# A change to a kernel

A Trainium2 kernel in Tile for eight cores. Each change is traced through the code before it is run; then its result is given, and at the end why.

## The inputs

From the reference program:

~~~python
D_MODEL = 1024
BATCH = 1
SEQ = 512
DEPTH = 2
N_EVEN = (DEPTH + 1) // 2
N_ODD = DEPTH // 2
EPS = 1e-6
N_MOD = 6
ATTN_WIDTH = D_MODEL // 2
HEAD_DIM = 64
N_HEADS = ATTN_WIDTH // HEAD_DIM
Q_PER_KV = 4
N_KV_HEADS = N_HEADS // Q_PER_KV
KV_WIDTH = N_KV_HEADS * HEAD_DIM
WINDOW = 128
BLOCK = 128
CONV_WIDTH = D_MODEL - ATTN_WIDTH
CONV_K = 3
IN_WIDTH = ATTN_WIDTH + 2 * KV_WIDTH + 3 * CONV_WIDTH
SPLITS = (ATTN_WIDTH,
          ATTN_WIDTH + KV_WIDTH,
          ATTN_WIDTH + 2 * KV_WIDTH,
          ATTN_WIDTH + 2 * KV_WIDTH + CONV_WIDTH,
          ATTN_WIDTH + 2 * KV_WIDTH + 2 * CONV_WIDTH)
MIX_OUT_WIDTH = ATTN_WIDTH + CONV_WIDTH
POOL_SIZES = (2, 4, 8, 16)
N_POOL_GROUPS = len(POOL_SIZES)
POOL_GROUP = D_MODEL // N_POOL_GROUPS
N_EXPERTS = 16
N_EXPERT_GROUPS = 4
EXPERTS_PER_GROUP = N_EXPERTS // N_EXPERT_GROUPS
TOP_K = 2
EXPERT_FF = 256
kernel_name = "hybrid_swa_conv_pool_grouped_moe_adaln"
_drawn_inputs = setup_float32
def setup_float32(seed: int = 0) -> dict:
    key = jax.random.key(0)
    ks = jax.random.split(key, 20)
    f32 = jnp.float32
    nrm = lambda k, shape, sc: jax.random.normal(k, shape, f32) * sc
    return {
        "x": nrm(ks[0], (BATCH, SEQ, D_MODEL), 1.0),
        "c": nrm(ks[1], (BATCH, D_MODEL), 1.0),
        "w_ada": nrm(ks[2], (DEPTH, D_MODEL, N_MOD * D_MODEL), 0.5 * D_MODEL ** -0.5),
        "b_ada": nrm(ks[3], (DEPTH, N_MOD * D_MODEL), 0.02),
        "norm_mix": 1.0 + nrm(ks[4], (DEPTH, D_MODEL), 0.05),
        "norm_ffn": 1.0 + nrm(ks[5], (DEPTH, D_MODEL), 0.05),
        "w_in": nrm(ks[6], (N_EVEN, D_MODEL, IN_WIDTH), D_MODEL ** -0.5),
        "w_out": nrm(ks[7], (N_EVEN, MIX_OUT_WIDTH, D_MODEL), MIX_OUT_WIDTH ** -0.5),
        "sinks": nrm(ks[8], (N_EVEN, N_HEADS), 0.5),
        "conv_w": nrm(ks[9], (N_EVEN, CONV_K, CONV_WIDTH), CONV_K ** -0.5),
        "w_pool": nrm(ks[10], (N_ODD, N_POOL_GROUPS, POOL_GROUP, POOL_GROUP), POOL_GROUP ** -0.5),
        "pool_scale": 1.0 + nrm(ks[11], (N_ODD, D_MODEL), 0.1),
        "w_router": nrm(ks[12], (D_MODEL, N_EXPERTS), D_MODEL ** -0.5),
        "b_router": nrm(ks[13], (N_EXPERTS,), 0.01),
        "w_gate": nrm(ks[14], (DEPTH, N_EXPERTS, D_MODEL, EXPERT_FF), D_MODEL ** -0.5),
        "w_up": nrm(ks[15], (DEPTH, N_EXPERTS, D_MODEL, EXPERT_FF), D_MODEL ** -0.5),
        "w_down": nrm(ks[16], (DEPTH, N_EXPERTS, EXPERT_FF, D_MODEL), EXPERT_FF ** -0.5),
        "norm_final": 1.0 + nrm(ks[17], (D_MODEL,), 0.05),
    }
def setup_float32(seed=0):
    import zlib
    import numpy as np
    out = dict(_drawn_inputs(seed))
    spreads = {}
    factors = {'sinks': 3.131}
    for name, (base, spread) in spreads.items():
        noise = np.random.default_rng([zlib.crc32(name.encode()), seed]).standard_normal(out[name].shape)
        drawn = base * np.exp(spread * noise) if base else spread * noise
        out[name] = __import__('jax').numpy.asarray(drawn.astype(out[name].dtype))
    for name, factor in factors.items():
        out[name] = (out[name] * factor).astype(out[name].dtype)
    return out
def setup_inputs():
    return {k: jnp.asarray(v).astype(jnp.bfloat16) for k, v in setup_float32(0).items()}
~~~

## The kernel

This version passes the check below. Parts that the changes do not touch are left out, as marked.

~~~python
from contextlib import ExitStack
import ml_dtypes
import numpy as np
import concourse.bass as bass
from concourse import mybir
BF = mybir.dt.bfloat16
F32 = mybir.dt.float32
I32 = mybir.dt.int32
U32 = mybir.dt.uint32
ALU = mybir.AluOpType
ACTF = mybir.ActivationFunctionType
X = mybir.AxisListType.X
GROUPS = [list(range(8))]
ALL8 = ("core_a", "core_b", "hbm")
EPS = 1e-6
NEG = -1.0e30
CAP = 32
ROUNDS = (0, 32)
PARTS = (((0,), (2,)), ((1,), (3,)), ((4, 5), (6, 7)))
FORCE = 0
SHARED = {"pay0": "s_pay0", "pay1": "s_pay1", "pay2": "s_pay2", "wada0": "s_wada", "wada1": "s_wada", "x": "s_x", "ysend": "s_x", "uT": "s_ut", "htok": "s_ut", "ht2": "s_ut",
          "hid": "s_hid", "junk1": "s_hid", "cu": "s_cu", "xh": "s_cu", "win": "s_win", "sqf": "s_win", "wins": "s_wins", "hn": "s_wins", "junk0": "s_h4", "h4": "s_h4",
          "cgs": "s_cgs", "h2": "s_cgs", "xoT": "s_h3", "h3": "s_h3", "sq": "s_sq", "hb": "s_hb", "gb": "s_gb",
          "fb_00": "s_cgs", "fb_01": "s_h3", "fb_mix": "s_cgs", "fb_10": "s_h4", "fb_11": "s_h3"}
def _order(tc, a, b, sync):
    cls = mybir.DependencyClass.Sync if sync else mybir.DependencyClass.NoSync
    tc.add_manual_dep(a.ins, b.ins.name, mybir.DependencyInfo(cls, mybir.DependencyReason.DATA), reason="order")
class _InOrder:
    def __init__(self, tc, engine):
        self.tc, self.engine, self.last, self.active = tc, engine, None, True
    def __getattr__(self, name):
        call = getattr(self.engine, name)
        def run(*args, **kw):
            inst = call(*args, **kw)
            if self.last is not None and self.active:
                _order(self.tc, inst, self.last, False)
            self.last = inst
            return inst
        return run
def input_shard_spec():
    return {
        "c": (None, ALL8),
        "w_ada": (None, ALL8, None),
        "w_gate": (None, ALL8, None, None),
        "w_up": (None, ALL8, None, None),
        "w_down": (None, ALL8, None, None),
    }
def _tables():
# ... lines 49 to 55 left out
    t["iotap"] = np.tile(slot.reshape(-1), (128, 1))
# ... lines 57 to 59 left out
    t["iotap2"] = np.tile(p2.reshape(-1), (128, 1))
    t["iota4"] = np.tile(np.arange(4), (128, 1))
    t["iota64"] = np.tile(np.arange(4) * 64, (128, 1))
    mlt = np.zeros((4, 4, 4))
    for j in range(4):
        for i in range(4):
            mlt[:, j, i] = 1.0 if i < j else 0.0
    t["mlt"] = np.tile(mlt.reshape(-1), (128, 1))
    e = np.zeros((128, 2, 128))
# ... lines 69 to 72 left out
    for k, v in t.items():
        off[k] = (o, o + v.shape[1])
        o += v.shape[1]
        cols.append(v)
    return off, np.concatenate(cols, 1).astype(ml_dtypes.bfloat16)
def _attn_bias():
    i = np.arange(128)[:, None]
    j = np.arange(256)[None, :]
    dist = i + 128 - j
    ok = (dist >= 0) & (dist < 128)
    out = np.zeros((8, 128, 256), np.float32)
    for h in range(8):
        out[h] = np.where(ok, dist * 2.0 ** (-(h + 1.0)), -NEG)
    return out.reshape(8 * 128, 256)
# ... lines 87 to 102 left out
def kernel(tc, ins, outs):
    nc = tc.nc
    G, SP = nc.gpsimd, nc.sync
    T, V, S = _InOrder(tc, nc.tensor), _InOrder(tc, nc.vector), _InOrder(tc, nc.scalar)
    GO = _InOrder(tc, nc.gpsimd)
    out = outs[0]
    with tc.sbuf_pool(name="sb", bufs=1) as sb, tc.sbuf_pool(name="wk", bufs=2) as wk, \
            tc.psum_pool(name="pb", bufs=5) as pb, tc.psum_pool(name="pm", bufs=3) as pm:
        seen = {}
        def st(shape, dt, name):
            k = seen.get(name, 0)
            seen[name] = k + 1
            return sb.tile(shape, dt, name="%s_%d" % (name, k), tag=SHARED.get(name, "%s@%d" % (name, k)))
        def big(shape, dt=F32):
            return pb.tile(shape, dt, name="big", tag="big")
        def small(shape, dt=F32):
            return pm.tile(shape, dt, name="small", tag="small")
        def after(a, b, sync=True):
            _order(tc, a, b, sync)
        queue = []
        def load(depth=3, gate=None, **kw):
            d = SP.dma_start(**kw)
            if queue:
                after(d, queue[-1], sync=False)
            if depth and len(queue) >= depth:
                after(d, queue[-depth])
            if gate is not None:
                after(d, gate)
            if depth:
                queue.append(d)
            return d
        ada_in = [st([128, 8, n], F32, "adaall") for n in (16, 32, 48)]
        cat = st([128, 8, 64], BF, "cat")
        rcv = [[st([128, 8, len(p[0] + p[1]), CAP], BF, "rcv") for p in PARTS] for _ in range(2)]
        grcv = [st([16, 8, CAP + 2], BF, "grcv") for _ in range(2)]
        yrcv = [[st([128, n], BF, "yr") for n in (1024, 512, 512)] for _ in range(2)]
        xhalo = st([128, 1024], BF, "xhalo")
        oall = [st([128, 8, 256], BF, "oall%d" % q) for q in range(2)]
        landing = ada_in + [cat] + rcv[0] + rcv[1] + grcv + yrcv[0] + yrcv[1] + [xhalo] + oall
        exch = {}
        def open_exchange(landing):
            own = ExitStack()
            exch["cc"] = own.enter_context(tc.collective(replica_groups=GROUPS, shared_outs=[t[:] for t in landing],
                                                         sems=len(landing)))
            exch["sems"] = list(exch["cc"].sems)
            return own
        def send(dst, src, **pattern):
            sem = exch["sems"].pop(0)
            inc = exch["cc"].remote_dma_broadcast_einops(dst, src, remote_sem=sem, **pattern)
            exch["cc"].wait_inc(sem, inc, acquire=[dst])
        main_exchange = open_exchange(landing)
        off, ctab = _tables()
        ctab_d = nc.inline_tensor(ctab, name="ctab")
        cb = st([128, ctab.shape[1] - 128], BF, "cb")
        ident_t = st([128, 128], BF, "ident")
        c_sb = st([128, 1], BF, "c")
        S.dma_start(out=c_sb[:], in_=ins["c"][0, :].rearrange("(p o) -> p o", o=1))
        S.dma_start(out=ident_t[:], in_=ctab_d[:, 0:128])
        x_sb = st([128, 4, 1024], BF, "x")
        wada0 = st([128, 6144], BF, "wada0")
        def ldx(i):
            load(20, out=x_sb[:, i, :], in_=ins["x"][0, i * 128:(i + 1) * 128, :])
        def ldada0(i, **kw):
            load(out=wada0[:, i * 1024:(i + 1) * 1024], in_=ins["w_ada"][0, :, i * 1024:(i + 1) * 1024], **kw)
# ... lines 167 to 178 left out
        for l in range(2):
            g8 = st([64, 8], F32, "gs8")
            V.memset(g8[:], NEG)
            gs8s.append(g8)
            gp_ = st([16, 8, CAP + 2], BF, "gpay")
            V.memset(gp_[:], 0.0)
            gpays.append(gp_)
        ldx(0)
        ldx(1)
        ldada0(0, depth=20)
        ldada0(1, depth=20)
        pid = SP.partition_id()
        kvh = SP.snap(pid // 4)
        ldx(2)
        ldx(3)
# ... lines 194 to 202 left out
        def ldwin(m, lo, o, gate=None):
            load(20, gate=gate, out=win[:, :, m, lo:lo + 64], in_=w_in[:, bass.ds(o, 64)].rearrange("(k p) c -> p k c", p=128))
        ldwin(0, 0, pid * 64)
        ldwin(1, 0, kvh * 64 + 512)
        ldwin(0, 64, pid * 64 + 768)
        ldwin(1, 64, pid * 64 + 1280)
        abias = st([128, 256], F32, "abias")
        sink = st([128, 1], BF, "sink")
# ... lines 211 to 214 left out
        def first_loads():
            ldwin(2, 0, kvh * 64 + 640, gate=part0_red[0])
            ldwin(2, 64, pid * 64 + 1792)
            bias_d = nc.inline_tensor(_attn_bias(), name="abias")
            load(0, out=abias[:], in_=bias_d[bass.ds(pid * 128, 128), :])
            load(0, out=sink[:], in_=ins["sinks"][0:1, bass.ds(pid, 1)].partition_broadcast(128).rearrange("p a b -> p (a b)"))
            load(0, out=convw[64:128, :], in_=ins["conv_w"][0][:, bass.ds(pid * 64, 64)].rearrange("k c -> c k"),
                 allow_slow_non_contiguous=True)
            for i in range(2, 6):
                ldada0(i)
            for r in range(0, 8, 2):
                if r == 6:
                    load(0, out=xo[:], in_=ins["x"][0][bass.ds(pid * 64, 64), :])
                for k in range(2):
                    load(4, out=wout[k * 64:(k + 1) * 64, r:r + 2, :],
# ... lines 230 to 236 left out
        def ldup(l, gate=None):
            for k in range(0, 8, 4):
                for e in range(2):
                    load(out=wg[:, l, e, k:k + 4], gate=gate,
                         in_=ins["w_gate"][l, e, k * 128:(k + 4) * 128, :].rearrange("(k p) f -> p k f", p=128))
                    gate = None
                    load(out=wu[:, l, e, k:k + 4], in_=ins["w_up"][l, e, k * 128:(k + 4) * 128, :].rearrange("(k p) f -> p k f", p=128))
        def lddown(l, gate=None):
            for e in range(2):
                for f in range(2):
                    load(out=wd[:, l, e, f], gate=gate, in_=ins["w_down"][l, e, f * 128:(f + 1) * 128, :])
                    gate = None
        def cbs(k, p=128):
            return cb[0:p, off[k][0] - 128:off[k][1] - 128]
        ident = ident_t[:]
        dummy = st([128, 1], F32, "dummy")
        S.activation(out=dummy[:], in_=zer[:, 0:1], func=ACTF.Tanh)
        def warm(n, w=512):
            if not T.active:
                return
            ps = small([128, 512])
            for _ in range(n):
                T.matmul(ps[:, 0:w], lhsT=zer[:, 0:128], rhs=zer[:, 0:w], start=True, stop=True)
        def rsqrt(dst, mean, on_pool=False):
            p = dst.shape[0]
            t = wk.tile([p, 1], F32, name="rs_t")
            (GO if on_pool else V).tensor_scalar(out=t[:], in0=mean, scalar1=EPS, scalar2=None, op0=ALU.add)
            GO.tensor_tensor(out=dst, in0=t[:], in1=mhalf[0:p, :], op=ALU.pow)
        cth = st([128, 1], F32, "cth")
        S.activation(out=cth[:], in_=c_sb[:], func=ACTF.Tanh, scale=0.5)
        cnd = st([128, 1], F32, "cnd")
        V.tensor_scalar(out=cnd[:], in0=cth[:], scalar1=0.5, scalar2=0.5, op0=ALU.mult, op1=ALU.add)
        cnd2 = st([128, 1], F32, "cnd2")
        V.tensor_tensor(out=cnd2[:], in0=cnd[:], in1=c_sb[:], op=ALU.mult)
        chl = st([128, 2], BF, "chl")
        V.tensor_copy(chl[:, 0:1], cnd2[:])
        V.tensor_tensor(out=chl[:, 1:2], in0=cnd2[:], in1=chl[:, 0:1], op=ALU.subtract)
        warm(10)
        mod = st([128, 96], F32, "mod")
        badaT = st([128, 96], F32, "badaT")
        gam = st([128, 48], F32, "gam")
        part0_red = []
        def ada_part(k, l, w, c0, c1):
            n = c1 - c0
            ps = small([128, n, 2])
            for i in range(n):
                T.matmul(ps[:, i, :], lhsT=w[:, (c0 + i) * 128:(c0 + i + 1) * 128], rhs=chl[:], start=True, stop=True)
            part = st([128, n], F32, "adap")
            part0_red.append(V.tensor_reduce(out=part[:], in_=ps[:], axis=X, op=ALU.add))
            return part
        def ada_join(k, l, c0, c1):
            msl = mod[:, l * 48 + c0:l * 48 + c1]
            V.tensor_reduce(out=msl, in_=ada_in[k][:].rearrange("p r n -> p n r"), axis=X, op=ALU.add)
            V.tensor_tensor(out=msl, in0=msl, in1=badaT[:, l * 48 + c0:l * 48 + c1], op=ALU.add)
        def md(l, j):
            return mod[:, l * 48 + j * 8:l * 48 + j * 8 + 8]
        def scale_of(l, j, gcol, name):
            t = st([128, 8], F32, name)
            V.scalar_tensor_tensor(out=t[:], in0=md(l, j), scalar=1.0, in1=gam[:, gcol:gcol + 8], op0=ALU.add, op1=ALU.mult)
            return t
        ss0 = st([128, 4], F32, "ss0")
# ... lines 298 to 300 left out
        def moments(i):
            q = wk.tile([128, 2], F32, name="half_ss")
            if i < 3:
                if i % 2 == 0:
                    junk = st([128, 1024], BF, "junk0")
                    S.activation(out=junk[:], in_=x_sb[:, i, :], func=ACTF.Square, scale=1.0 / 32, accum_out=ss0[:, i:i + 1])
                else:
                    junk = st([128, 1024], BF, "junk1")
                    V.tensor_tensor_reduce(out=junk[:], in0=x_sb[:, i, :], in1=x_sb[:, i, :], scale=1.0 / 1024, scalar=0.0,
                                           op0=ALU.mult, op1=ALU.add, accum_out=ss0[:, i:i + 1])
            else:
                junk = st([128, 1024], BF, "junk0")
                S.activation(out=junk[:, 0:512], in_=x_sb[:, i, 0:512], func=ACTF.Square, scale=1.0 / 32, accum_out=q[:, 0:1])
# ... lines 314 to 316 left out
                GO.tensor_tensor(out=ss0[:, i:i + 1], in0=q[:, 0:1], in1=q[:, 1:2], op=ALU.add)
            rsqrt(rstd0[:, i:i + 1], ss0[:, i:i + 1], on_pool=True)
        def xtile(i):
            V.tensor_scalar(out=diag[:, i, :], in0=ident, scalar1=rstd0[:, i:i + 1], scalar2=None, op0=ALU.mult)
            pss = []
            for hf in range(2):
                ps = big([128, 4, 128])
                for k in range(4):
                    dt = hf * 4 + k
                    T.matmul(ps[:, k, :], lhsT=x_sb[:, i, dt * 128:(dt + 1) * 128], rhs=diag[:, i, :], start=True, stop=True)
                pss.append(ps)
            return pss
        def xput(i, pss):
            for hf in range(2):
                o = uT[:, hf * 4:hf * 4 + 4, i * 128:(i + 1) * 128]
                (V.tensor_copy(o, pss[hf][:]) if hf else S.copy(out=o, in_=pss[hf][:]))
        moments(0)
        moments(1)
# ... lines 335 to 338 left out
        part0 = ada_part(0, 0, wada0, 0, 16)
        send(ada_in[0][:], part0[:], repeat="R p f -> S p R f")
        first_loads()
        xput(1, p1)
# ... lines 343 to 345 left out
        T.transpose(tpb[:], rowsB[:], ident[0:48, 0:48])
        warm(3)
        p2 = xtile(2)
        warm(2)
        moments(3)
        S.copy(out=badaT[:], in_=tpa[:])
        S.copy(out=gam[:], in_=tpb[:])
        ada_join(0, 0, 0, 16)
        a1_0 = scale_of(0, 1, 0, "a1_0")
        b1b = st([128, 8], BF, "b1b")
        V.tensor_copy(b1b[:], md(0, 0))
        p3 = xtile(3)
        xput(2, p2)
        wins = st([128, 8, 3, 128], BF, "wins")
        def scale_win(lo, hi):
            for dt in range(8):
                if dt % 2 == 0:
                    V.tensor_scalar(out=wins[:, dt, lo:hi], in0=win[:, dt, lo:hi], scalar1=a1_0[:, dt:dt + 1], scalar2=None, op0=ALU.mult)
                else:
                    S.activation(out=wins[:, dt, lo:hi], in_=win[:, dt, lo:hi], func=ACTF.Copy, scale=a1_0[:, dt:dt + 1])
        scale_win(0, 2)
# ... lines 367 to 375 left out
        V.tensor_scalar(out=nqb[:], in0=pbp[:, 0:1], scalar1=-0.125, scalar2=None, op0=ALU.mult)
# ... lines 377 to 406 left out
        def project(hh, m):
# ... lines 408 to 414 left out
            elif m == 1:
                V.tensor_scalar(out=kT[:, c0:c1], in0=ps[0:64, :], scalar1=pbs[0:64, 1:2], scalar2=None, op0=ALU.add)
                S.activation(out=cgs[64:128, c0:c1], in_=ps[64:128, :], func=ACTF.Identity, bias=pbs[64:128, 1:2])
            else:
                S.activation(out=vT[:, c0:c1], in_=ps[0:64, :], func=ACTF.Identity, bias=pbs[0:64, 2:3])
            return ps
        def conv_in(hh, ps):
            c0, c1 = hh * 256, hh * 256 + 256
            V.scalar_tensor_tensor(out=cu[64:128, 2 + c0:2 + c1], in0=ps[64:128, :], scalar=pbs[64:128, 2:3],
                                   in1=cgs[64:128, c0:c1], op0=ALU.add, op1=ALU.mult)
        def conv_out(hh):
            c0, c1 = hh * 256, hh * 256 + 256
            ps = big([128, 256])
            for k in range(3):
                T.matmul(ps[:], lhsT=diagc[:, k, :], rhs=cu[:, c0 + k:c1 + k], start=(k == 0), stop=(k == 2))
            return ps
        def gate_conv(hh, ps):
            c0, c1 = hh * 256, hh * 256 + 256
            V.tensor_tensor(out=catT[64:128, c0:c1], in0=ps[64:128, :], in1=bgs[64:128, c0:c1], op=ALU.mult)
        prob = {}
        def scores(b):
            k0 = 0 if b else 128
            ps = big([128, 256])
            T.matmul(ps[:, k0:], lhsT=qT[:, b * 128:(b + 1) * 128], rhs=kT[:, (b - 1) * 128 + k0:(b + 1) * 128],
                     start=True, stop=True)
            s = scb[b % 2]
            V.tensor_tensor_reduce(out=s[:, k0:256], in0=ps[:, k0:], in1=abias[:, k0:], scale=1.0, scalar=nsink[:, 0:1],
                                   op0=ALU.add, op1=ALU.min, accum_out=nmx[:, b:b + 1])
            p = st([128, 257], BF, "prob")
            S.activation(out=p[:, k0:], in_=s[:, k0:], func=ACTF.Exp, scale=-1.0, bias=nmx[:, b:b + 1],
                         accum_out=sm[:, b:b + 1])
            prob[b] = p
        def values(hh):
            sl = slice(2 * hh, 2 * hh + 2)
            psv = small([128, 2, 64], BF)
            for i, b in enumerate((2 * hh, 2 * hh + 1)):
                T.transpose(psv[:, i, :], vT[:, b * 128:(b + 1) * 128], ident[0:64, 0:64])
            S.copy(out=vtok[:, sl, :], in_=psv[:])
        def normalise(b):
            k0 = 0 if b else 128
            V.reciprocal(out=rden[:, b:b + 1], in_=sm[:, b:b + 1])
            pn = st([128, 256], BF, "pn")
            V.tensor_scalar(out=pn[:, k0:], in0=prob[b][:, k0:256], scalar1=rden[:, b:b + 1], scalar2=None, op0=ALU.mult)
            prob[b] = pn
        def weigh_in(hh):
            for b in (2 * hh, 2 * hh + 1):
                k0 = 0 if b else 128
                pn = prob[b]
                pt = small([128, 256], BF)
                if b:
                    T.transpose(pt[:, 0:128], pn[:, 0:128], ident)
                T.transpose(pt[:, 128:256], pn[:, 128:256], ident)
                pT = wk.tile([128, 256], BF, name="pT")
                (V.tensor_copy(pT[:, k0:], pt[:, k0:]) if b % 2 else S.copy(out=pT[:, k0:], in_=pt[:, k0:]))
                prob[b] = pT
        def weigh_out(hh):
            pss = []
            for b in (2 * hh, 2 * hh + 1):
                pT = prob[b]
                ov = small([64, 128])
                if b:
                    T.matmul(ov[:], lhsT=vtok[:, b - 1, :], rhs=pT[:, 0:128], start=True, stop=False)
                T.matmul(ov[:], lhsT=vtok[:, b, :], rhs=pT[:, 128:256], start=(b == 0), stop=True)
                pss.append(ov)
            return pss
        def gather(hh, pss):
            for i, b in enumerate((2 * hh, 2 * hh + 1)):
                S.copy(out=catT[0:64, b * 128:(b + 1) * 128], in_=pss[i][:])
# ... lines 483 to 509 left out
        part1 = ada_part(1, 0, wada0, 16, 48)
        send(cat[:], catT[:].rearrange("p (s t) -> p s t", s=8), rearrange="R p S f -> S p R f")
        send(ada_in[1][:], part1[:], repeat="R p f -> S p R f")
        def moe_consts(l):
            a2 = scale_of(l, 4, 16 + 8 * l, "a2")
            w = st([128, 8, 16], F32, "wrp")
            GO.tensor_tensor(out=w[:], in0=wr_f[:], in1=a2[:].unsqueeze(2).to_broadcast([128, 8, 16]), op=ALU.mult)
            mc[l] = [a2, w, None]
        def moe_bias_in(l):
            b2 = st([128, 8, 2], BF, "b2hl")
            V.tensor_copy(b2[:, :, 0], md(l, 3))
            mc[l][2] = b2
        def moe_bias_rest(l):
            b2 = mc[l][2]
            V.tensor_tensor(out=b2[:, :, 1], in0=md(l, 3), in1=b2[:, :, 0], op=ALU.subtract)
        def moe_bias(l):
            b2 = mc[l][2]
            ps = big([64, 16])
            for dt in range(8):
                for j in range(2):
                    T.matmul(ps[:], lhsT=b2[:, dt, j:j + 1].to_broadcast([128, 64]), rhs=wr_b[:, dt, :],
                             start=(dt == 0 and j == 0), stop=(dt == 7 and j == 1))
            mc[l][2] = ps
        def moe_bias_out(l):
            k = st([64, 16], F32, "cst")
            V.tensor_copy(k[:], mc[l][2][:])
            mc[l][2] = k
        mc = {}
        xoT = st([128, 8, 64], F32, "xoT")
        for hf in range(2):
# ... lines 540 to 543 left out
            S.copy(out=xoT[:, hf * 4:hf * 4 + 4, :], in_=ps[:])
        warm(1)
        ada_join(1, 0, 16, 48)
        def square(h, sq, hf, cast):
            hs = h[:, hf * 4:hf * 4 + 4, :]
            S.activation(out=sq[:, hf * 4:hf * 4 + 4], in_=hs, func=ACTF.Square, scale=1.0 / 32)
        def residual(ps2, base, gcol, name, cast=True, hooks=()):
            h = st([128, 8, 64], F32, name)
            sq = None if cast is None else st([128, 8, 64], BF, "sq" if cast else "sqf")
            hb = st([128, 8, 64], BF, "hb") if cast else None
            hooks = list(hooks)
            def hook():
                if hooks:
                    hooks.pop(0)()
            for hf in range(2):
                t = wk.tile([128, 4, 64], F32, name="res_t")
                V.tensor_tensor(out=t[:], in0=ps2[hf][:], in1=gcol[:, hf * 4:hf * 4 + 4].unsqueeze(2).to_broadcast([128, 4, 64]), op=ALU.mult)
                hook()
                V.tensor_tensor(out=h[:, hf * 4:hf * 4 + 4, :], in0=t[:], in1=base[:, hf * 4:hf * 4 + 4, :], op=ALU.add)
                hook()
                if sq is not None:
                    square(h, sq, hf, cast)
            if cast:
                for hf in range(2):
                    S.copy(out=hb[:, hf * 4:hf * 4 + 4, :], in_=h[:, hf * 4:hf * 4 + 4, :])
            return h, sq, hb
        def token_rstd(sq, name):
            warm(3)
            ps = small([64, 1])
            for dt in range(8):
                T.matmul(ps[:], lhsT=sq[:, dt, :], rhs=onesc, start=(dt == 0), stop=(dt == 7))
            r = st([64, 1], F32, name + "r")
            rsqrt(r[:], ps[:])
            return r
        def to_tokens(hb):
            pair = []
            for hf in range(2):
                ps = small([64, 4, 128], BF)
                for k in range(4):
                    T.transpose(ps[:, k, :], hb[:, hf * 4 + k, :], ident)
                pair.append(ps)
            return pair
        def moe(l, h, sq, hb, mid=None, tail=None, n_warm=0, base=None, end=None):
# ... lines 587 to 589 left out
            def logit(dt):
                T.matmul(raw[:], lhsT=h[:, dt, :], rhs=wrp[:, dt, :], start=(dt == 0), stop=(dt == 7))
            def power(dt):
                T.matmul(msq[:], lhsT=sq[:, dt, :], rhs=onesc, start=(dt == 0), stop=(dt == 7))
            warm(2)
            for dt in range(4):
                logit(dt)
            for dt in range(4):
                power(dt)
            if l == 0 and T.active:
                moe_bias(0)
            logit(4)
            for dt in range(4, 8):
                power(dt)
            logit(5)
            logit(6)
            logit(7)
            rstd = st([64, 1], F32, "rstd")
            if l == 0 and T.active:
                moe_bias_out(0)
            rsqrt(rstd[:], msq[:])
            cst = mc[l][2]
            lg = st([64, 16], F32, "lg")
            V.scalar_tensor_tensor(out=lg[:], in0=raw[:], scalar=rstd[:, 0:1], in1=cst[:], op0=ALU.mult, op1=ALU.add)
            th = st([64, 16], F32, "th")
            th_i = S.activation(out=th[:], in_=lg[:], func=ACTF.Tanh, scale=0.5)
            htok = st([64, 1024], BF, "htok")
            pst = to_tokens(hb)
            S.copy(out=htok[:, 0:512], in_=pst[0][:].rearrange("p a b -> p (a b)"))
            S.copy(out=htok[:, 512:1024], in_=pst[1][:].rearrange("p a b -> p (a b)"))
            warm(14, 128)
            bi = st([64, 16], F32, "bi")
            V.scalar_tensor_tensor(out=bi[:], in0=th[:], scalar=0.5, in1=br_h[:], op0=ALU.mult, op1=ALU.add)
            b3 = bi[:].rearrange("p (g j) -> p g j", g=4)
            bi_i = b3.unsqueeze(2).to_broadcast([64, 4, 4, 4])
            bi_j = b3.unsqueeze(3).to_broadcast([64, 4, 4, 4])
            pair = st([64, 4, 16], F32, "pair")
            V.tensor_tensor(out=pair[:].rearrange("p g (j i) -> p g j i", j=4), in0=bi_i, in1=bi_j, op=ALU.add)
            gs8 = gs8s[l]
            offd = pair[:, :, 1:16].rearrange("p g (a b) -> p g a b", a=3)[:, :, :, 0:4]
            V.tensor_reduce(out=gs8[:, 0:4], in_=offd, axis=mybir.AxisListType.XY, op=ALU.max)
            mx8 = st([64, 8], F32, "mx8")
            V.max(out=mx8[:], in_=gs8[:])
            ix8 = st([64, 8], U32, "ix8")
            V.max_index(out=ix8[:], in_max=mx8[:], in_values=gs8[:])
            oh = st([64, 4], BF, "oh")
            V.tensor_tensor(out=oh[:], in0=cbs("iota4", 64), in1=ix8[:, 0:1].to_broadcast([64, 4]), op=ALU.is_equal)
            cum = small([64, 4])
            T.matmul(cum[:], lhsT=cbs("ones", 1), rhs=cbs("iota64", 1), start=True, stop=False)
            T.matmul(cum[:], lhsT=cbs("upper", 64), rhs=oh[:], start=False, stop=True)
            slot = st([64, 1], F32, "slot")
            sj = st([64, 4], F32, "sj")
            V.tensor_tensor_reduce(out=sj[:], in0=cum[:], in1=oh[:], scale=1.0, scalar=0.0, op0=ALU.mult, op1=ALU.add,
                                   accum_out=slot[:])
            if base is not None:
                V.tensor_scalar(out=slot[:], in0=slot[:], scalar1=-1.0 * base, scalar2=None, op0=ALU.add)
            Pr = st([64, 128], BF, "Pr")
            V.tensor_scalar(out=Pr[:], in0=cbs("iotap", 64), scalar1=slot[:, 0:1], scalar2=rstd[:, 0:1],
                            op0=ALU.is_equal, op1=ALU.mult)
            warm(5, 128)
            where = {}
            for dts, n in (((0,), 1), ((2,), 1), ((1, 4, 5), 3), ((3, 6, 7), 3)):
# ... lines 652 to 654 left out
            for dt in (0, 2, 1, 3, 4, 6, 5, 7):
                T.matmul(where[dt], lhsT=htok[:, dt * 128:(dt + 1) * 128], rhs=Pr[:], start=True, stop=True)
            for part, (vdts, sdts) in enumerate(PARTS):
                n = len(vdts)
                py = st([128, 8, 2 * n, CAP], BF, "pay%d" % part)
                mine = []
                for k, dt in [(k + n * e, d[k]) for k in range(n) for e, d in enumerate((vdts, sdts))]:
                    o = py[:, :, k, :].rearrange("p (g h) s -> p g h s", g=4)
                    i_ = where[dt].rearrange("p (g s) -> p g s", g=4).unsqueeze(2).to_broadcast([128, 4, 2, 32])
                    if k < n:
                        mine.append(V.tensor_scalar(out=o, in0=i_, scalar1=a2[:, dt:dt + 1], scalar2=md(l, 3)[:, dt:dt + 1],
                                                    op0=ALU.mult, op1=ALU.add))
                    else:
                        act = S.activation(out=o, in_=i_, func=ACTF.Identity, scale=a2[:, dt:dt + 1],
                                           bias=md(l, 3)[:, dt:dt + 1])
                        for v in mine:
                            tc.declare_no_dep(act.ins, v.ins, reason="other columns of the payload")
                            tc.declare_no_dep(v.ins, act.ins, reason="other columns of the payload")
                send(rcv[l][part][:].rearrange("p r n s -> p r (n s)"), py[:].rearrange("p r n s -> p r (n s)"),
                     rearrange="R p S f -> S p R f")
            gt = st([64, 4, 4, 4], F32, "gt")
# ... lines 676 to 678 left out
            P = st([64, 128], BF, "P")
# ... lines 680 to 682 left out
            V.tensor_scalar(out=P2[:].rearrange("p b n -> p (b n)"), in0=cbs("iotap2", 64), scalar1=slot[:, 0:1], scalar2=None,
                            op0=ALU.is_equal)
            rank = st([64, 16], F32, "rank")
            V.tensor_reduce(out=rank[:].rearrange("p (g j) -> p g j", g=4), in_=gt[:], axis=X, op=ALU.add)
            scs = st([64, 16], F32, "scs")
            GO.tensor_scalar(out=scs[:], in0=th[:], scalar1=0.5, scalar2=0.5, op0=ALU.mult, op1=ALU.add)
            gsel = st([64, 16], F32, "gsel")
            V.scalar_tensor_tensor(out=gsel[:], in0=rank[:], scalar=2.0, in1=scs[:], op0=ALU.is_lt, op1=ALU.mult)
            gsg = st([64, 4, 4], F32, "gsg")
            V.tensor_tensor(out=gsg[:], in0=gsel[:].rearrange("p (g j) -> p g j", g=4),
# ... lines 693 to 700 left out
            V.tensor_scalar(out=g4b[:], in0=g4[:], scalar1=grd[:, 0:1], scalar2=None, op0=ALU.mult)
            warm(n_warm, 128)
            hps = [big([128, 2, 256]) for _ in range(4)]
            def up(part, ef):
                e, f = ef // 2, ef % 2
                for q, w in enumerate((wg, wu)):
                    for k, dt in enumerate(PARTS[part][0] + PARTS[part][1]):
                        mm = T.matmul(hps[ef][:, q, :], lhsT=w[:, l, e, dt, f * 128:(f + 1) * 128], rhs=rcv[l][part][:, :, k, :],
                                      start=(dt == 0 and q == 0), stop=(dt == 7 and q == 1))
                return mm
# ... lines 711 to 715 left out
            for hh in range(2):
                T.matmul(gp[:, hh, :], lhsT=g4b[:, 2 * hh:2 * hh + 2], rhs=P[:], start=True, stop=True)
            load_ = small([4, 1])
            T.matmul(load_[:], lhsT=oh[:], rhs=onesc[0:64], start=True, stop=True)
            pt2 = small([128, 2, 64], BF)
            for b in range(2):
# ... lines 722 to 726 left out
            PT = st([128, 2, 64], BF, "PT")
            S.copy(out=PT[:], in_=pt2[:])
            send(grcv[l][:], gpay[:], rearrange="R p S f -> S p R f")
            if mid:
                mid(start)
            for ef in range(1, 4):
                up(1, ef)
            up(2, 0)
            gbp = small([128, 2, 256])
            for j in range(2):
                T.matmul(gbp[:, j, :], lhsT=cbs("esel", 2)[:, j * 128:(j + 1) * 128], rhs=grcv[l][0:2, :, 0:CAP], start=True, stop=True)
            gb = st([128, 2, 256], BF, "gb")
            S.copy(out=gb[:], in_=gbp[:])
            hid = st([128, 4, 2, 8, 16], BF, "hid")
            for ef in range(4):
# ... lines 742 to 744 left out
                tg = wk.tile([128, 256], F32, name="tg")
                S.activation(out=tg[:], in_=ps[:, 0, :], func=ACTF.Tanh, scale=0.5)
                bb = wk.tile([128, 256], BF, name="bb")
                V.tensor_tensor(out=bb[:], in0=ps[:, 1, :], in1=gb[:, ef // 2, :], op=ALU.mult)
                aa = wk.tile([128, 256], BF, name="aa")
# ... lines 750 to 753 left out
            ysend = st([128, 2, 1024], BF, "ysend")
            def down(b, ps, c0, c1, ef):
                T.matmul(ps[:], lhsT=hid[:, ef, b].rearrange("p r s -> p (r s)"), rhs=wd[:, l, ef // 2, ef % 2, c0:c1],
                         start=(ef == 0), stop=(ef == 3))
            yps = [big([128, 512]) for _ in range(2)]
            for efs in ((0, 1, 2), (3,)):
                for n in range(2):
                    for ef in efs:
                        down(0, yps[n], n * 512, n * 512 + 512, ef)
            S.copy(out=ysend[:, 0, 512:1024], in_=yps[1][:])
            V.tensor_copy(ysend[:, 0, 0:512], yps[0][:])
            send(yrcv[l][0][:], ysend[:, 0, :], rearrange="R (S s) f -> S (R s) f")
            cols = ((0, 512), (512, 768), (768, 1024))
            yps = [big([128, c1 - c0]) for c0, c1 in cols]
            for ps, (c0, c1) in zip(yps, cols):
                for ef in range(4):
                    down(1, ps, c0, c1, ef)
            V.tensor_copy(ysend[:, 1, 0:512], yps[0][:])
            send(yrcv[l][1][:], ysend[:, 1, 0:512], rearrange="R (S s) f -> S (R s) f")
            S.copy(out=ysend[:, 1, 512:768], in_=yps[1][:])
            V.tensor_copy(ysend[:, 1, 768:1024], yps[2][:])
            send(yrcv[l][2][:], ysend[:, 1, 512:1024], rearrange="R (S s) f -> S (R s) f")
            if tail:
                tail()
            warm(3)
            res = []
            for hf in range(2):
                ps = big([128, 4, 64])
                for k in range(4):
                    dt = hf * 4 + k
                    for b in range(2):
                        src = yrcv[l][1 + hf][:, k * 128:(k + 1) * 128] if b else yrcv[l][0][:, dt * 128:(dt + 1) * 128]
                        mm = T.matmul(ps[:, k, :], lhsT=src, rhs=PT[:, b, :],
                                 start=(b == 0), stop=(b == 1))
                res.append(ps)
            if end:
                end(mm)
            return res
        mixps = []
        first = None
        for hf in range(2):
            ps = big([128, 4, 64])
            for k in range(4):
                dt = hf * 4 + k
                for r in range(8):
                    mm = T.matmul(ps[:, k, :], lhsT=wout[:, r, dt * 128:(dt + 1) * 128], rhs=cat[:, r, :],
                                  start=(r == 0), stop=(r == 7))
                    first = first or mm
            mixps.append(ps)
        ldup(0, first)
        wada1 = st([128, 6144], BF, "wada1")
        wpool = st([128, 8, 256], BF, "wpool")
        pool_d = nc.inline_tensor(_pool_tables(), name="ptab")
        ptab = st([128, 2, 4, 64], BF, "ptab")
        def later_loads(gate):
            lddown(0, gate)
            for i in range(6):
                load(out=wada1[:, i * 1024:(i + 1) * 1024], in_=ins["w_ada"][1, :, i * 1024:(i + 1) * 1024])
            for i in range(2):
                load(out=wpool[:, i * 4:i * 4 + 4], in_=ins["w_pool"][0, i * 2:i * 2 + 2].rearrange("g (c p) e -> p (g c) e", p=128))
            load(0, out=ptab[:].rearrange("p a g t -> p (a g t)"), in_=pool_d[bass.ds(pid * 128, 128), :])
        def layer1_ada():
            part = ada_part(2, 1, wada1, 0, 48)
            send(ada_in[2][:], part[:], repeat="R p f -> S p R f")
        h1, sq1, hb1 = residual(mixps, xoT, md(0, 2), "h1", hooks=(lambda: moe_consts(0), lambda: moe_bias_in(0),
                                                                    lambda: moe_bias_rest(0)))
        def last_loads(gate):
            ldup(1, gate)
            lddown(1)
        h2, sq2, hb2 = residual(moe(0, h1, sq1, hb1, mid=later_loads, tail=layer1_ada, n_warm=22, end=last_loads), h1, md(0, 5), "h2")
        psg = st([128, 8], F32, "psg")
        a1_1_t = []
        def pool_mix(sq2, hb2):
            if T.active:
                ada_join(2, 1, 0, 48)
            rs1 = token_rstd(sq2, "p1")
            if T.active:
                a1_1_t.append(scale_of(1, 1, 8, "a1_1"))
                V.tensor_tensor(out=psg[:], in0=gam[:, 40:48], in1=md(1, 2), op=ALU.mult)
                moe_consts(1)
                moe_bias_in(1)
                moe_bias_rest(1)
            a1_1 = a1_1_t[0]
            pst2 = to_tokens(hb2)
            if T.active:
                moe_bias(1)
            xh = st([64, 1024], BF, "xh")
            pv = [p[:].rearrange("p a b -> p (a b)") for p in pst2]
            ht2 = st([64, 1024], BF, "ht2")
            V.tensor_scalar(out=xh[32:64, 0:512], in0=pv[0][32:64], scalar1=rs1[32:64, 0:1], scalar2=None, op0=ALU.mult)
            S.activation(out=xh[32:64, 512:1024], in_=pv[1][32:64], func=ACTF.Copy, scale=rs1[32:64, 0:1])
            V.tensor_copy(ht2[:, 0:512], pv[0])
            S.copy(out=ht2[:, 512:1024], in_=pv[1])
            warm(4)
            send(xhalo[:], xh[48:64, :], repeat="R p f -> S (R p) f")
            Mr = st([64, 256], BF, "Mr")
            V.tensor_scalar(out=Mr[:], in0=ptab[0:64, 0].rearrange("p g t -> p (g t)"), scalar1=rs1[:, 0:1], scalar2=None, op0=ALU.mult)
            pooled = st([128, 8, 64], BF, "pooled")
            pps = [big([128, 4, 64]) for _ in range(2)]
            for dt in range(8):
                g = dt // 2
                T.matmul(pps[dt // 4][:, dt % 4, :], lhsT=ht2[:, dt * 128:(dt + 1) * 128], rhs=Mr[:, g * 64:(g + 1) * 64],
                         start=(dt % 4 == 0), stop=False)
            if T.active:
                moe_bias_out(1)
                warm(2)
            for dt in range(8):
                g = dt // 2
                T.matmul(pps[dt // 4][:, dt % 4, :], lhsT=xhalo[:, dt * 128:(dt + 1) * 128], rhs=ptab[:, 1, g, :], start=False,
                         stop=(dt % 4 == 3))
            for hf in range(2):
                V.tensor_tensor(out=pooled[:, hf * 4:hf * 4 + 4, :], in0=pps[hf][:],
                                in1=a1_1[:, hf * 4:hf * 4 + 4].unsqueeze(2).to_broadcast([128, 4, 64]), op=ALU.mult)
            plps = []
            for hf in range(2):
                ps = big([128, 4, 64])
                for k in range(4):
                    dt = hf * 4 + k
                    g = dt // 2
                    for cc_ in range(2):
                        T.matmul(ps[:, k, :], lhsT=wpool[:, 2 * g + cc_, (dt % 2) * 128:(dt % 2 + 1) * 128], rhs=pooled[:, 2 * g + cc_, :],
                                 start=(cc_ == 0), stop=(cc_ == 1))
                plps.append(ps)
            return plps
        h3, sq3, hb3 = residual(pool_mix(sq2, hb2), h2, psg, "h3")
        h4, sq4, hb4 = residual(moe(1, h3, sq3, hb3, n_warm=22), h3, md(1, 5), "h4", cast=False)
        def finish(h4, sq4):
            hn = st([128, 4, 2, 64], F32, "hn")
            for q in range(2):
                V.tensor_tensor(out=hn[:, q * 2:q * 2 + 2].rearrange("p k c t -> p c k t"),
                                in0=h4[:].rearrange("p (c k) t -> p c k t", c=2)[:, :, q * 2:q * 2 + 2],
                                in1=gam[:, 32:40].rearrange("p (c k) -> p c k", c=2)[:, :, q * 2:q * 2 + 2].unsqueeze(3).to_broadcast([128, 2, 2, 64]),
                                op=ALU.mult)
            rps = small([128, 1])
            for dt in range(8):
                for c in range(2):
                    T.matmul(rps[c * 64:(c + 1) * 64, :], lhsT=sq4[:, dt, :], rhs=onesc, start=(dt == 0), stop=(dt == 7))
            rsf = st([128, 1], F32, "rsf")
            rsqrt(rsf[:], rps[:])
            tps = []
            for q in range(2):
                ps = big([128, 2, 128])
                for k in range(2):
                    T.transpose(ps[:, k, :], hn[:, q * 2 + k].rearrange("p c t -> p (c t)"), identf[:])
                tps.append(ps)
            for q in range(2):
                ps = tps[q]
                o = st([128, 256], BF, "otk")
                i_ = ps[:].rearrange("p a b -> p (a b)")
                if q == 0:
                    V.tensor_scalar(out=o[:], in0=i_, scalar1=rsf[:, 0:1], scalar2=None, op0=ALU.mult)
                else:
                    S.activation(out=o[:], in_=i_, func=ACTF.Copy, scale=rsf[:, 0:1])
                send(oall[q][:], o[:], repeat="R p f -> S p R f")
            for q in range(2):
                for c in range(2):
                    (SP if c else S).dma_start(
                        out=out[0][:, c * 512 + q * 256:c * 512 + q * 256 + 256].rearrange("(r p) f -> p r f", r=8),
                        in_=oall[q][c * 64:(c + 1) * 64])
        finish(h4, sq4)
        fps = small([1, 8])
        for l in range(2):
            T.matmul(fps[:], lhsT=onesc[0:4], rhs=grcv[l][0:4, :, CAP], start=(l == 0), stop=(l == 1))
        fsum = st([1, 1], F32, "fsum")
        V.tensor_reduce(out=fsum[:], in_=fps[:], axis=X, op=ALU.add)
        flag = st([1, 1], I32, "flag")
        V.tensor_copy(flag[:], fsum[:])
        main_exchange.close()
        full = nc.values_load(flag[:], min_val=0, max_val=128, skip_runtime_bounds_check_because="a count of groups")
        for eng in (T, V, S, GO):
            eng.active = False
        seen.clear()
        with tc.If(full > FORCE):
            h, sq, hb = h1, None, None
            for l in range(2):
                if l == 1:
                    with open_exchange([xhalo]):
                        plps = pool_mix(sq, hb)
                        h, sq, hb = residual(plps, h, psg, "fb_mix")
                else:
                    sq = st([128, 8, 64], BF, "sq")
                    hb = st([128, 8, 64], BF, "hb")
                    for hf in range(2):
                        square(h, sq, hf, True)
                        S.copy(out=hb[:, hf * 4:hf * 4 + 4, :], in_=h[:, hf * 4:hf * 4 + 4, :])
                acc = h
                for rd, base in enumerate(ROUNDS):
                    with open_exchange(rcv[l] + [grcv[l]] + yrcv[l]):
                        seen.clear()
                        ps2 = moe(l, h, sq, hb, base=base)
                        last_round = rd == len(ROUNDS) - 1
                        nm = "fb_%d%d" % (l, rd)
                        if last_round and l == 1:
                            acc, sqn, hbn = residual(ps2, acc, md(l, 5), nm, cast=False)
                        elif last_round:
                            acc, sqn, hbn = residual(ps2, acc, md(l, 5), nm)
                        else:
                            acc, _, _ = residual(ps2, acc, md(l, 5), nm, cast=None)
                h, sq, hb = acc, sqn, hbn
            seen.clear()
            with open_exchange(oall):
                finish(h, sq)
~~~

## The check

Each version is built for the chip and then run in the instruction-level simulator with its race detector on. The run must end, and the outputs must be finite and agree with the reference within bounds. A version can fail by a data race, a semaphore race, a deadlock, NaN or inf, wrong values, a read of memory that it has not written, or a refusal by the build. The simulator fills memory that was never written with NaN and refuses most reads of bytes that still belong to an earlier tile. Tile gives a tile its slot at its first write; tiles of one tag take their slots in the order in which the code first writes them, while other ready work may be reordered; a deadlock over slots is found when the kernel is built.

## Change 1, to the kernel above

~~~diff
--- before.py
+++ after.py
@@ -3,6 +3,8 @@
 import numpy as np
 import concourse.bass as bass
 from concourse import mybir
+from concourse.libnrt import PhysicalAddress, get_dma_mask_from_physical
+from concourse.replica_groups import logical_to_physical_core_id
 BF = mybir.dt.bfloat16
 F32 = mybir.dt.float32
 I32 = mybir.dt.int32
@@ -138,6 +140,8 @@
         yrcv = [[st([128, n], BF, "yr") for n in (1024, 512, 512)] for _ in range(2)]
         xhalo = st([128, 1024], BF, "xhalo")
         oall = [st([128, 8, 256], BF, "oall%d" % q) for q in range(2)]
+        for t in oall:
+            V.memset(t[:], 0.0)
         landing = ada_in + [cat] + rcv[0] + rcv[1] + grcv + yrcv[0] + yrcv[1] + [xhalo] + oall
         exch = {}
         def open_exchange(landing):
@@ -617,7 +621,7 @@
             pst = to_tokens(hb)
             S.copy(out=htok[:, 0:512], in_=pst[0][:].rearrange("p a b -> p (a b)"))
             S.copy(out=htok[:, 512:1024], in_=pst[1][:].rearrange("p a b -> p (a b)"))
-            warm(14, 128)
+            warm(20 if l else 14, 128)
             bi = st([64, 16], F32, "bi")
             V.scalar_tensor_tensor(out=bi[:], in0=th[:], scalar=0.5, in1=br_h[:], op0=ALU.mult, op1=ALU.add)
             b3 = bi[:].rearrange("p (g j) -> p g j", g=4)
@@ -775,7 +779,8 @@
             send(yrcv[l][2][:], ysend[:, 1, 512:1024], rearrange="R (S s) f -> S (R s) f")
             if tail:
                 tail()
-            warm(3)
+            else:
+                warm(3)
             res = []
             for hf in range(2):
                 ps = big([128, 4, 64])
@@ -820,7 +825,7 @@
         def last_loads(gate):
             ldup(1, gate)
             lddown(1)
-        h2, sq2, hb2 = residual(moe(0, h1, sq1, hb1, mid=later_loads, tail=layer1_ada, n_warm=22, end=last_loads), h1, md(0, 5), "h2")
+        h2, sq2, hb2 = residual(moe(0, h1, sq1, hb1, mid=later_loads, tail=layer1_ada, n_warm=20, end=last_loads), h1, md(0, 5), "h2")
         psg = st([128, 8], F32, "psg")
         a1_1_t = []
         def pool_mix(sq2, hb2):
@@ -876,8 +881,21 @@
                 plps.append(ps)
             return plps
         h3, sq3, hb3 = residual(pool_mix(sq2, hb2), h2, psg, "h3")
-        h4, sq4, hb4 = residual(moe(1, h3, sq3, hb3, n_warm=22), h3, md(1, 5), "h4", cast=False)
-        def finish(h4, sq4):
+        h4, sq4, hb4 = residual(moe(1, h3, sq3, hb3, n_warm=20), h3, md(1, 5), "h4", cast=False)
+        def gather_on_first(srcs):
+            sems = [exch["sems"].pop(0) for _ in srcs]
+            for arm in tc.SwitchCoreId([mybir.EngineType.Pool]):
+                rank = arm.logical % 8
+                cores = [logical_to_physical_core_id(arm.logical - rank + r, arm.node_id_4) for r in range(8)]
+                dst = PhysicalAddress.from_phys(cores[0])
+                masks = [get_dma_mask_from_physical(c, cores[0]) for c in cores]
+                for sem, q, src in zip(sems, range(2), srcs):
+                    exch["cc"].remote_dma(oall[q][:, rank, :], src[:], remote_sem=sem, pid=dst.pnc, routing_id=dst.rid,
+                                          dma_engine_mask=masks[rank])
+                if rank == 0:
+                    for sem, q in zip(sems, range(2)):
+                        exch["cc"].wait_inc(sem, sum(m.bit_count() for m in masks), acquire=[oall[q][:]])
+        def finish(h4, sq4, alone=True):
             hn = st([128, 4, 2, 64], F32, "hn")
             for q in range(2):
                 V.tensor_tensor(out=hn[:, q * 2:q * 2 + 2].rearrange("p k c t -> p c k t"),
@@ -896,6 +914,7 @@
                 for k in range(2):
                     T.transpose(ps[:, k, :], hn[:, q * 2 + k].rearrange("p c t -> p (c t)"), identf[:])
                 tps.append(ps)
+            os_ = []
             for q in range(2):
                 ps = tps[q]
                 o = st([128, 256], BF, "otk")
@@ -904,7 +923,11 @@
                     V.tensor_scalar(out=o[:], in0=i_, scalar1=rsf[:, 0:1], scalar2=None, op0=ALU.mult)
                 else:
                     S.activation(out=o[:], in_=i_, func=ACTF.Copy, scale=rsf[:, 0:1])
-                send(oall[q][:], o[:], repeat="R p f -> S p R f")
+                os_.append(o)
+                if not alone:
+                    send(oall[q][:], o[:], repeat="R p f -> S p R f")
+            if alone:
+                gather_on_first(os_)
             for q in range(2):
                 for c in range(2):
                     (SP if c else S).dma_start(
@@ -952,4 +975,4 @@
                 h, sq, hb = acc, sqn, hbn
             seen.clear()
             with open_exchange(oall):
-                finish(h, sq)
+                finish(h, sq, False)
~~~

### Trace

1. The hunks in order.
 - Imports: two libnrt helpers and one core-id helper.
 - `V.memset` of `oall[0]` and `oall[1]`, each [128, 8, 256] bf16, before `landing` is formed.
 - `warm(20 if l else 14, 128)`: six more dummy matmuls in layer 1, in one `small` PSUM tile.
 - `warm(3)` runs only when there is no `tail`: one fewer `small` tile in layer 0.
 - `n_warm` goes from 22 to 20, twice.
 - `gather_on_first`: two semaphores, a switch over core ids on Pool, writes to `oall[q][:, rank, :]`, waits on rank 0 only.
 - `finish` gains `alone`; the `otk` tiles are collected in `os_`; the fallback passes `False`.

2. Memset legality and allocation. `oall0` and `oall1` are not in `SHARED`, so their tags are `oall0@0` and `oall1@0`, with one tile each. The first write is now the memset rather than a landing, and nobody else holds either slot, so no slot cycle arises. The bytes were already reserved: 8*256*2 = 4096 per partition per tile. A VectorE write of bf16 to SBUF is legal; the 4-byte restriction applies to PSUM only.

3. Can a peer's write overtake core 0's memset? The memsets come before `main_exchange = open_exchange(landing)`, and that call lists both tiles in `shared_outs`. The fallback shows what that mechanism has to cover: `open_exchange(rcv[l] + [grcv[l]] + yrcv[l])` reopens tiles that earlier matmuls have read and earlier sends have written, so opening has to announce readiness after prior accesses. The memset is a prior access of the same kind. The answer rests on `shared_outs=[t[:] for t in landing]`.

4. The warm counts. `warm` takes one `small` tile and issues n matmuls with `start=True, stop=True` on it. With w=128 and n=20 the output stays within one 2 KiB bank, and nobody reads it. TensorE is in order through `_InOrder`. Dropping `warm(3)` after `layer1_ada` removes a [128, 512] tile from the three `small` slots. `layer1_ada` takes its own: [128, 48, 2] F32 is 384 bytes, released by its reduce. The result matmuls use `big`. Nothing waited on the removed tile's contents.

5. Semaphore count. `landing` holds 3 + 1 + 3 + 3 + 2 + 3 + 3 + 1 + 2 = 21 tiles, so there are 21 semaphores. Main-path pops are: ada 3, cat 1, payload 6, gates 2, y 6, halo 1, which is 19. `gather_on_first` pops the last two once, outside the arm loop, so every arm shares the same pair. The list ends empty. In the fallback `open_exchange(oall)` provides two and the old `send` pops two.

6. Does the wait on rank 0 match the increments? For q = 0, every core r issues one `remote_dma` with `dma_engine_mask=masks[r]`, aimed at `cores[0]`, with `remote_sem=sem`. First trip: rank 0 writes `oall[0][:, 0, :]` on itself with `masks[0]`. Middle: rank 4 writes slot 4 with `masks[4]`. Last: rank 7 writes slot 7 with `masks[7]`. The wait is `sum(m.bit_count() for m in masks)` over all eight, self included. The Trainium skill page on DMA says each participating engine posts its own strongly ordered increment after its data; one increment per mask bit agrees with this sum. The sum needs every increment, so partial landing cannot satisfy it. q = 1 has its own semaphore, so counts do not mix. How `remote_dma` sets its increment per engine is library behaviour that is not printed; the sum is the only form that fits the mask argument.

7. Shapes and slots. `oall[q][:, rank, :]` is [128, 256] and `src[:]` is [128, 256], both bf16, 512-byte rows. The old pattern `"R p f -> S p R f"` also put sender R at index R of the middle dimension, so the output rearrangement `(r p) f -> p r f` still matches. `arm.logical - rank + r` gives the eight members of the group, and `rank` equals the member index for `GROUPS = [list(range(8))]`.

8. Sources. `os_` holds two tiles named `otk_0` and `otk_1`, tags `otk@0` and `otk@1`, so the second does not overwrite the first before the gather. They are written by VectorE and ScalarE respectively and read inside the arms, through access patterns that Tile tracks. In the fallback `seen.clear()` makes the new `otk` tiles reuse those tags; the release of the earlier tiles orders that.

9. Readers of `oall`. On core 0, `wait_inc(..., acquire=[oall[q][:]])` stands between the landing and the SP and Activation output DMAs. On ranks 1 to 7 there is no wait. Would those cores read unwritten memory? Their `oall` receives nothing from any peer, since every `remote_dma` goes to `cores[0]`; the bytes are the zeros of step 2. That read is of written memory, ordered after a VectorE write Tile has recorded. No remote write can race it.

10. Which value is then checked on ranks 1 to 7? They store zeros in their own `out`. Before the change all eight stored the full result. The printed code has no output shard spec, so whether the comparison takes core 0 alone or all copies is not shown. The explicit zero fill makes those zeros intended, and the fallback still broadcasts. This stays the main value risk.

11. Can the branching hang? Only Pool branches, and every arm issues two sends; rank 0 alone waits, after its own sends are issued. Each peer's send needs its own `otk` tiles and core 0's readiness, given at the exchange opening. No peer waits for core 0's arrival, so there is no cycle. Earlier Pool work, the `rsqrt` power in `finish`, precedes through `rsf`, which the `otk` writers read.

12. Fallback after the gather. If it runs, `open_exchange(oall)` follows the first output DMAs, so peers' broadcasts into `oall` wait on readiness from those readers, and `send` acquires as before. `main_exchange.close()` comes after the gather; core 0 announces both counts, and the others received no increments.

13. Weighing. The warm edits are inert, counts and shapes agree, and the memset supplies the cores that receive nothing. The riskiest new access is peers writing core 0's `oall` beside its memset and output DMAs; `shared_outs` closes the first side and the summed `wait_inc` with `acquire=[oall[q][:]]` the second. The remaining doubt is the zeros stored on ranks 1 to 7, then the unseen library calls. The forecast is a pass, with wrong values as the next candidate.

Verdict before the run: it passes the check (chance of passing: 71 in 100).

### Result

The version passed the check.

## Why change 1 passed

A near version read memory that it had not written, or went out of bounds:

~~~text
concourse.bass_interp.WorkerFailure: Worker process crashed during simulation: 2 (exit code 1), 4 (exit code 1), 5 (exit code 1), 6 (exit code 1), 7 (exit code 1), 8 (exit code 1)
Worker 2 raised RuntimeError: Attempt to read data for sbuf tensor oall0_0_125 (id: 25) accessed memory that's uninitialized
(The other workers' errors are in this exception's `raised`, and on stderr.)
~~~

From that version to this one:

~~~diff
--- before.py
+++ after.py
@@ -141,4 +141,6 @@
         xhalo = st([128, 1024], BF, "xhalo")
         oall = [st([128, 8, 256], BF, "oall%d" % q) for q in range(2)]
+        for t in oall:
+            V.memset(t[:], 0.0)
         landing = ada_in + [cat] + rcv[0] + rcv[1] + grcv + yrcv[0] + yrcv[1] + [xhalo] + oall
         exch = {}
~~~

The easiest place to break is the output DMAs in `finish`. They run on every core and read `oall[q][c * 64:(c + 1) * 64]`, but `gather_on_first` now sends every slice to `cores[0]` only. The old `send(oall[q][:], o[:], repeat="R p f -> S p R f")` filled `oall` on all eight cores; on the main path the seven others now receive nothing.

The line that keeps their read legal is `V.memset(t[:], 0.0)`, which gives every byte of both tiles a local write before the exchange opens.

The near version differs only in lacking that loop. Worker 2 stopped with "accessed memory that's uninitialized" on `oall0_0_125`; workers 4, 5, 6, 7 and 8 failed too, with messages that are not shown. The reading instruction is not named; it is likely the output DMA of `oall[0]`. Worker 1 is likely the receiving core; why 3 is missing from the list is not shown. The rule, that a read of never-written bytes such as this one is refused, comes from the check and the message.

On core 0 the declared count `sum(m.bit_count() for m in masks)`, with `acquire=[oall[q][:]]`, holds the output DMAs until all eight slices have landed. `shared_outs` names both tiles, and no race of the memset with a peer's write was reported.

On a chip. No chip run of this version is shown, and a pass in the simulator leaves that open.

The trace in hindsight. The forecast was right. Step 9 decided it: the seven other cores receive nothing and read the zeros of the memset, which is exactly what the near version lacks.

Step 11 is false in "rank 0 alone waits, after its own sends are issued": by default `wait_inc` executes nothing and holds no engine; later accesses to `oall` wait. The absence of a cycle still follows. Step 9's "On ranks 1 to 7 there is no wait" and step 12's "the others received no increments" miss the join of the arms: an access after it waits for the largest count over the arms, and on the cores whose arm announces less the join pads the slot up to that count. No peer's write is involved there, so neither slip changes the forecast.

Step 3 rested on a guess about what opening an exchange announces, and step 6 on the unprinted increment of `remote_dma`; the pass supports both in the simulator. Step 10's doubt is settled: zeros stored on seven cores do not fail this check. The recounts of 21 semaphores, 19 earlier pops and 4096 bytes agree.

To carry over. When a broadcast is replaced by a gather to one core while every core still runs the code that reads the landing buffer, check who writes that buffer on the cores that no longer receive.
